# A change to a kernel

A Trainium2 kernel in Tile for eight cores. Each change is traced through the code before it is run; then its result is given, and at the end why.

## The reference

~~~python
import math
import jax, jax.numpy as jnp
from jax import lax
import numpy as np
D_MODEL = 1024
BATCH = 1
SEQ = 512
DEPTH = 1
H_A = 8
DQK_A = D_MODEL // 16
DV_A = D_MODEL // 8
QK_A = H_A * DQK_A
V_A = H_A * DV_A
CHUNK = 64
CONV_K = 4
H_B = 8
HD_B = D_MODEL // 8
W_B = H_B * HD_B
QBLK = 128
D_FF = 4 * D_MODEL
EPS = 1e-6
IN_SIZES = (QK_A, QK_A, V_A, V_A, H_A, H_A, W_B, W_B, W_B, D_MODEL, D_MODEL)
IN_COLS = sum(IN_SIZES)
kernel_name = "hybrid_mlstm_stickbreaking_block"
def rms_norm(x, g):
    xf = x.astype(jnp.float32)
    y = xf * lax.rsqrt(jnp.mean(xf * xf, axis=-1, keepdims=True) + EPS)
    return (y * g.astype(jnp.float32)).astype(x.dtype)
def head_rms_norm(x, g):
    xf = x.astype(jnp.float32)
    y = xf * lax.rsqrt(jnp.mean(xf * xf, axis=-1, keepdims=True) + EPS)
    return y * g.astype(jnp.float32)
def causal_conv(x, w):
    S = x.shape[1]
    xp = jnp.pad(x, ((0, 0), (CONV_K - 1, 0), (0, 0)))
    y = xp[:, 0:S] * w[0]
    for j in range(1, CONV_K):
        y = y + xp[:, j:j + S] * w[j]
    return y
def mlstm_chunkwise(q, k, v, i_pre, f_pre):
    B, S, H, _ = q.shape
    NC = S // CHUNK
    to_chunks = lambda a: jnp.moveaxis(a.astype(jnp.float32).reshape(B, NC, CHUNK, H, -1), 3, 1)
    q = to_chunks(q)
    k = to_chunks(k) * (DQK_A ** -0.5)
    v = to_chunks(v)
    gate = lambda a: jnp.moveaxis(a.astype(jnp.float32).reshape(B, NC, CHUNK, H), 3, 1)
    logf = jax.nn.log_sigmoid(gate(f_pre))
    ig = gate(i_pre)
    b = jnp.cumsum(logf, axis=-1)
    b_last = b[..., -1]
    a = b_last[..., None] - b + ig
    m_loc = jnp.max(a, axis=-1)
    w = jnp.exp(a - m_loc[..., None])
    S_loc = jnp.einsum('bhcs,bhcsk,bhcsv->bhckv', w, k, v)
    n_loc = jnp.einsum('bhcs,bhcsk->bhck', w, k)
    def step(carry, inp):
        S_prev, n_prev, m_prev = carry
        S_l, n_l, m_l, bl = inp
        m_new = jnp.maximum(bl + m_prev, m_l)
        sp = jnp.exp(bl + m_prev - m_new)
        sl = jnp.exp(m_l - m_new)
        S_new = sp[..., None, None] * S_prev + sl[..., None, None] * S_l
        n_new = sp[..., None] * n_prev + sl[..., None] * n_l
        return (S_new, n_new, m_new), (S_prev, n_prev, m_prev)
    init = (jnp.zeros_like(S_loc[:, :, 0]), jnp.zeros_like(n_loc[:, :, 0]), jnp.zeros_like(m_loc[:, :, 0]))
    xs = (jnp.moveaxis(S_loc, 2, 0), jnp.moveaxis(n_loc, 2, 0), jnp.moveaxis(m_loc, 2, 0), jnp.moveaxis(b_last, 2, 0))
    _, (S0, n0, m0) = lax.scan(step, init, xs)
    S0 = jnp.moveaxis(S0, 0, 2)
    n0 = jnp.moveaxis(n0, 0, 2)
    m0 = jnp.moveaxis(m0, 0, 2)
    causal = jnp.tril(jnp.ones((CHUNK, CHUNK), dtype=bool))
    D = jnp.where(causal, b[..., :, None] - b[..., None, :] + ig[..., None, :], -jnp.inf)
    b_inter = b + m0[..., None]
    m_t = jnp.maximum(b_inter, jnp.max(D, axis=-1))
    P = jnp.exp(D - m_t[..., None]) * jnp.einsum('bhctk,bhcsk->bhcts', q, k)
    inter = jnp.exp(b_inter - m_t)
    num = jnp.einsum('bhcts,bhcsv->bhctv', P, v) + inter[..., None] * jnp.einsum('bhctk,bhckv->bhctv', q, S0)
    den = jnp.sum(P, axis=-1) + inter * jnp.einsum('bhctk,bhck->bhct', q, n0)
    h = num / jnp.maximum(jnp.abs(den), jnp.exp(-m_t))[..., None]
    return jnp.moveaxis(h, 1, 3).reshape(B, S, H, DV_A)
def stick_breaking(q, k, v):
    S = q.shape[1]
    scale = HD_B ** -0.5
    outs = []
    for blk in range(S // QBLK):
        t0, t1 = blk * QBLK, (blk + 1) * QBLK
        z = jnp.einsum('bqhd,bshd->bhqs', q[:, t0:t1], k[:, :t1]) * scale
        t_idx = t0 + jnp.arange(QBLK)
        s_idx = jnp.arange(t1)
        strict = s_idx[None, :] < t_idx[:, None]
        log_keep = jnp.where(strict, jax.nn.log_sigmoid(-z), 0.0)
        suffix = lax.cumsum(log_keep, axis=3, reverse=True) - log_keep
        A = jnp.where(strict, jnp.exp(jax.nn.log_sigmoid(z) + suffix), 0.0)
        outs.append(jnp.einsum('bhqs,bshd->bqhd', A, v[:, :t1]))
    return jnp.concatenate(outs, axis=1)
def setup_float32(seed: int = 0) -> dict:
    key = jax.random.key(0)
    ks = jax.random.split(key, 15)
    n = jax.random.normal
    f32 = jnp.float32
    x = n(ks[0], (BATCH, SEQ, D_MODEL), f32)
    norm_mix_g = 1.0 + 0.1 * n(ks[1], (DEPTH, D_MODEL), f32)
    w_in = n(ks[2], (DEPTH, D_MODEL, IN_COLS), f32) * D_MODEL ** -0.5
    b_if = jnp.concatenate([0.5 * n(ks[3], (DEPTH, H_A), f32),
                            3.0 + 0.5 * n(ks[4], (DEPTH, H_A), f32)], axis=-1)
    b_gate = 0.02 * n(ks[5], (DEPTH, 2 * D_MODEL), f32)
    conv_w = n(ks[6], (DEPTH, CONV_K, 2 * QK_A), f32) * CONV_K ** -0.5
    mlstm_norm_g = 1.0 + 0.1 * n(ks[7], (DEPTH, V_A), f32)
    sb_q_norm_g = 1.0 + 0.1 * n(ks[8], (DEPTH, HD_B), f32)
    sb_k_norm_g = 1.0 + 0.1 * n(ks[9], (DEPTH, HD_B), f32)
    w_out = n(ks[10], (DEPTH, D_MODEL, D_MODEL), f32) * D_MODEL ** -0.5
    norm_mlp_g = 1.0 + 0.1 * n(ks[11], (DEPTH, D_MODEL), f32)
    w_up = n(ks[12], (DEPTH, D_MODEL, D_FF), f32) * D_MODEL ** -0.5
    w_down = n(ks[13], (DEPTH, D_FF, D_MODEL), f32) * D_FF ** -0.5
    return {"x": x, "norm_mix_g": norm_mix_g, "w_in": w_in, "b_if": b_if, "b_gate": b_gate,
            "conv_w": conv_w, "mlstm_norm_g": mlstm_norm_g, "sb_q_norm_g": sb_q_norm_g,
            "sb_k_norm_g": sb_k_norm_g, "w_out": w_out, "norm_mlp_g": norm_mlp_g,
            "w_up": w_up, "w_down": w_down}
def reference_float32(x, norm_mix_g, w_in, b_if, b_gate, conv_w, mlstm_norm_g, sb_q_norm_g, sb_k_norm_g,
              w_out, norm_mlp_g, w_up, w_down):
    B, S, _ = x.shape
    split_idx = np.cumsum(IN_SIZES)[:-1].tolist()
    for l in range(DEPTH):
        h = rms_norm(x, norm_mix_g[l])
        p = h @ w_in[l]
        q_a, k_a, v_a, o_a, i_a, f_a, q_b, k_b, v_b, g_a, g_b = jnp.split(p, split_idx, axis=-1)
        qk_a = jax.nn.silu(causal_conv(jnp.concatenate([q_a, k_a], axis=-1), conv_w[l]))
        q_a, k_a = qk_a[..., :QK_A], qk_a[..., QK_A:]
        i_pre = i_a.astype(jnp.float32) + b_if[l, :H_A].astype(jnp.float32)
        f_pre = f_a.astype(jnp.float32) + b_if[l, H_A:].astype(jnp.float32)
        h_a = mlstm_chunkwise(q_a.reshape(B, S, H_A, DQK_A), k_a.reshape(B, S, H_A, DQK_A),
                              v_a.reshape(B, S, H_A, DV_A), i_pre, f_pre)
        h_a = head_rms_norm(h_a, mlstm_norm_g[l].reshape(H_A, DV_A)).reshape(B, S, V_A)
        y_a = jax.nn.sigmoid(o_a.astype(jnp.float32)) * h_a
        qn = head_rms_norm(q_b.reshape(B, S, H_B, HD_B), sb_q_norm_g[l])
        kn = head_rms_norm(k_b.reshape(B, S, H_B, HD_B), sb_k_norm_g[l])
        y_b = stick_breaking(qn, kn, v_b.reshape(B, S, H_B, HD_B).astype(jnp.float32)).reshape(B, S, W_B)
        gates = jax.nn.sigmoid(jnp.concatenate([g_a, g_b], axis=-1).astype(jnp.float32)
                               + b_gate[l].astype(jnp.float32))
        y = gates[..., :D_MODEL] * y_a + gates[..., D_MODEL:] * y_b
        x = x + y.astype(x.dtype) @ w_out[l]
        h2 = rms_norm(x, norm_mlp_g[l])
        x = x + jnp.square(jax.nn.relu(h2 @ w_up[l])) @ w_down[l]
    return x
_drawn_inputs = setup_float32
def setup_float32(seed=0):
    import zlib
    import numpy as np
    out = dict(_drawn_inputs(seed))
    spreads = {}
    factors = {'b_gate': 8.0, 'sb_q_norm_g': 3.372, 'sb_k_norm_g': 3.151}
    for name, (base, spread) in spreads.items():
        noise = np.random.default_rng([zlib.crc32(name.encode()), seed]).standard_normal(out[name].shape)
        drawn = base * np.exp(spread * noise) if base else spread * noise
        out[name] = __import__('jax').numpy.asarray(drawn.astype(out[name].dtype))
    for name, factor in factors.items():
        out[name] = (out[name] * factor).astype(out[name].dtype)
    return out
def setup_inputs():
    return {k: jnp.asarray(v).astype(jnp.bfloat16) for k, v in setup_float32(0).items()}
def reference(**inputs):
    out = reference_float32(**{k: v.astype(jnp.float32) for k, v in inputs.items()})
    return jax.tree.map(lambda v: v.astype(jnp.bfloat16), out)
~~~

## The kernel

This version passes the check below. Lines that stand in the diff are not repeated here, as marked.

~~~python
import math
from concourse import bass, mybir
BF = mybir.dt.bfloat16
F32 = mybir.dt.float32
AF = mybir.ActivationFunctionType
OP = mybir.AluOpType
GROUPS = [list(range(8))]
AX = ("core_a", "core_b", "hbm")
EPS = 1e-6
BIG = 1.0e30
def input_shard_spec():
    return {
        "mlstm_norm_g": (None, AX),
        "w_up": (None, None, "hbm"),
        "w_down": (None, "hbm", None),
    }
def bc(ap, shape):
    return ap.to_broadcast(shape)
def kernel(tc, ins, outs):
    nc = tc.nc
    PE, ACT, DVE, GP, SP = nc.tensor, nc.scalar, nc.vector, nc.gpsimd, nc.sync
    x_d = ins["x"][0]
# ... lines 23 to 69 stand in the diff
            SP.dma_start(out=wout[:, k:k + 2], in_=wo_v[:, k:k + 2])
        wup = S([128, 8, 2048], BF, "wup")
        wu_v = ins["w_up"][0].rearrange("(k p) c -> p k c", p=128)
        for f in range(0, 2048, 256):
            SP.dma_start(out=wup[:, :, f:f + 256], in_=wu_v[:, :, f:f + 256])
        wdn = S([128, 16, 1024], BF, "wdn")
        wd_v = ins["w_down"][0].rearrange("(k p) c -> p k c", p=128)
# ... lines 77 to 298 stand in the diff
        for h in range(2):
            DVE.tensor_tensor(ysv[:, :, h, :], t1[:].rearrange("p (g t) -> p g t", g=4), t2[:].rearrange("p (g t) -> p g t", g=4), op=OP.add)
        with tc.collective(replica_groups=GROUPS, shared_outs=[yrecv[:]], sems=1) as cc:
            (r,) = cc.sems
            inc = cc.remote_dma_broadcast_einops(yrecv[:], ysend[:], remote_sem=r, rearrange="R p S f -> S p R f")
            cc.wait_inc(r, inc, acquire=[yrecv[:]])
# ... lines 305 to 366 stand in the diff
~~~

## The check

Each version is built for the chip and then run in the instruction-level simulator with its race detector on. The run must end, and the outputs must be finite and agree with the reference within bounds. A version can fail by a data race, a semaphore race, a deadlock, NaN or inf, wrong values, a read of memory that it has not written, or a refusal by the build. The simulator fills memory that was never written with NaN and refuses most reads of bytes that still belong to an earlier tile. Tile gives a tile its slot at its first write; tiles of one tag take their slots in the order in which the code first writes them, while other ready work may be reordered; a deadlock over slots is found when the kernel is built. The race detector takes semaphore waits and drains, with what follows from them, as order. Queue order serves between TensorE's matmuls and transposes, except in the row-tile case below; on another engine it does not order a compute instruction's write after an earlier compute instruction's read, whatever the distance. It also counts as data races, when nothing orders them, two engines on one PSUM bank and 32-partition quadrant, reads included; two matmuls from different row tiles of one tiling mode into one bank and quadrant; and two Pool instructions in which different Q7 cores both read or both write the same 16 partitions, the cores being counted from each operand's start partition. A wait on an engine's compute instruction covers its earlier compute instructions. Most reads of SBUF or PSUM bytes last written under another tensor's name are refused, padding included.

## Change 1, to the kernel above

~~~diff
--- before.py
+++ after.py
@@ -23,47 +23,35 @@
     w_in = ins["w_in"][0].rearrange("(k p) c -> p k c", p=128)
     out = outs[0][0]
     pid = SP.partition_id()
+    gpid = GP.partition_id()
     with (
         tc.sbuf_pool(name="sb", bufs=1) as sb,
         tc.psum_pool(name="ps", bufs=1) as psp,
     ):
         def S(shape, dt, name, tag=None):
             return sb.tile(shape, dt, name=name, tag=tag or name)
-        def P(shape, name, dt=F32):
-            return psp.tile(shape, dt, name=name, tag="bank", bufs=8)
+        def P(shape, name, b):
+            return psp.tile(shape, F32, name=name, tag="b%d" % b, bufs=1)
         x_sb = S([128, 4, 1024], BF, "x_sb")
         for i in range(4):
             SP.dma_start(out=x_sb[:, i, :], in_=x_d[i * 128:(i + 1) * 128, :])
-        vrow = S([32, 128], BF, "vrow")
-        GP.memset(vrow[:], 0.0)
-        ACT.dma_start(out=vrow[0:8, :], in_=ins["norm_mix_g"][0].rearrange("(k p) -> k p", p=128))
-        wtok = S([128, 8, 512], BF, "wtok")
+        vrow1 = S([8, 128], BF, "vrow1")
+        ACT.dma_start(out=vrow1[:], in_=ins["norm_mix_g"][0].rearrange("(k p) -> k p", p=128))
+        wtok = S([128, 8, 514], BF, "wtok")
         wfe = S([128, 8, 512], BF, "wfe")
-        wgt = S([128, 8, 2], BF, "wgt")
+        w16 = S([128, 8, 16], BF, "w16")
         def wload(dst, off):
             SP.dma_start(out=dst, in_=w_in[:, :, bass.ds(pid * 128 + off, 128)])
         wload(wtok[:, :, 256:384], 3088)
+        SP.dma_start(out=w16[:], in_=w_in[:, :, 3072:3088])
         wload(wtok[:, :, 384:512], 4112)
-        for t in range(2):
-            SP.dma_start(out=wgt[:, :, t:t + 1], in_=w_in[:, :, bass.ds(pid + 3072 + 8 * t, 1)])
-        bif = S([128, 2], BF, "bif")
-        SP.dma_start(out=bif[:], in_=ins["b_if"][:, :].rearrange("o (t h) -> o t h", t=2)[:, :, bass.ds(pid, 1)].rearrange("o t h -> o (t h)").to_broadcast([128, 2]))
+        SP.dma_start(out=wfe[:, :, 0:64], in_=w_in[:, :, bass.ds(pid * 64, 64)])
+        SP.dma_start(out=wfe[:, :, 64:128], in_=w_in[:, :, bass.ds(pid * 64 + 512, 64)])
         wload(wtok[:, :, 0:128], 1024)
         wload(wtok[:, :, 128:256], 5136)
-        SP.dma_start(out=wfe[:, :, 0:64], in_=w_in[:, :, bass.ds(pid * 64, 64)])
-        SP.dma_start(out=wfe[:, :, 64:128], in_=w_in[:, :, bass.ds(pid * 64 + 512, 64)])
-        ACT.dma_start(out=vrow[8:16, :], in_=ins["norm_mlp_g"][0].rearrange("(k p) -> k p", p=128))
-        ACT.dma_start(out=vrow[16:17, :], in_=ins["mlstm_norm_g"][:, :])
-        ACT.dma_start(out=vrow[17:18, :], in_=ins["sb_q_norm_g"][:, :])
-        ACT.dma_start(out=vrow[18:19, :], in_=ins["sb_k_norm_g"][:, :])
-        SP.dma_start(out=vrow[19:21, :], in_=ins["b_gate"][0].rearrange("(t c) -> t c", t=2)[:, bass.ds(pid * 128, 128)])
-        SP.dma_start(out=vrow[21:25, 0:64], in_=ins["conv_w"][0][:, bass.ds(pid * 64, 64)])
-        SP.dma_start(out=vrow[21:25, 64:128], in_=ins["conv_w"][0][:, bass.ds(pid * 64 + 512, 64)])
         wload(wfe[:, :, 128:256], 2048)
         wload(wfe[:, :, 256:384], 6160)
         wload(wfe[:, :, 384:512], 7184)
-        x_own = S([128, 1024], BF, "x_own")
-        SP.dma_start(out=x_own[:], in_=x_d[bass.ds(nc.s_assert_within(pid >> 1, 0, 3) * 128, 128), :])
         wout = S([128, 8, 1024], BF, "wout")
         wo_v = ins["w_out"][0].rearrange("(k p) c -> p k c", p=128)
         for k in range(0, 8, 2):
@@ -77,222 +65,269 @@
         for c in range(0, 1024, 256):
             for k in range(0, 16, 8):
                 SP.dma_start(out=wdn[:, k:k + 8, c:c + 256], in_=wd_v[:, k:k + 8, c:c + 256])
+        ones_b = S([128, 128], BF, "ones_b")
+        DVE.memset(ones_b[:], 1.0)
+        negh = S([128, 8], F32, "negh")
+        DVE.memset(negh[:], -0.5)
+        zer = S([128, 512], F32, "zer")
+        DVE.memset(zer[:], 0.0)
+        vrow2 = S([32, 128], BF, "vrow2")
+        DVE.memset(vrow2[:], 0.0)
         ones_f = S([128, 128], F32, "ones_f")
-        GP.memset(ones_f[:], 1.0)
+        DVE.memset(ones_f[:], 1.0)
+        negones = S([128, 128], BF, "negones")
+        DVE.memset(negones[:], -1.0)
+        vaug = S([128, 4, 129], BF, "vaug")
+        DVE.memset(vaug[:, :, 128:129], 1.0)
+        qkp = S([128, 515], BF, "qkp")
+        DVE.memset(qkp[:, 0:3], 0.0)
+        warm = S([128, 512], BF, "warm")
+        DVE.memset(warm[:], 0.0)
+        ident = S([128, 128], BF, "ident")
+        GP.affine_select(out=ident[:], in_=ones_b[:], pattern=[[-1, 128]], compare_op=OP.is_equal, fill=0.0, base=0, channel_multiplier=1)
+        bif = S([128, 2], BF, "bif")
+        GP.dma_start(out=vrow2[17:18, :], in_=ins["sb_q_norm_g"][:, :])
+        GP.dma_start(out=vrow2[18:19, :], in_=ins["sb_k_norm_g"][:, :])
+        GP.dma_start(out=vrow2[8:16, :], in_=ins["norm_mlp_g"][0].rearrange("(k p) -> k p", p=128))
+        GP.dma_start(out=vrow2[16:17, :], in_=ins["mlstm_norm_g"][:, :])
+        GP.dma_start(out=bif[:], in_=ins["b_if"][:, :].rearrange("o (t h) -> o t h", t=2)[:, :, bass.ds(gpid, 1)].rearrange("o t h -> o (t h)").to_broadcast([128, 2]))
+        GP.dma_start(out=vrow2[19:21, :], in_=ins["b_gate"][0].rearrange("(t c) -> t c", t=2)[:, bass.ds(gpid * 128, 128)])
+        GP.dma_start(out=vrow2[21:25, 0:64], in_=ins["conv_w"][0][:, bass.ds(gpid * 64, 64)])
+        GP.dma_start(out=vrow2[21:25, 64:128], in_=ins["conv_w"][0][:, bass.ds(gpid * 64 + 512, 64)])
+        junk = S([128, 1024], BF, "junk")
+        junk2 = S([128, 128], BF, "junk2")
+        ACT.activation(out=junk2[:, 0:8], in_=negh[:], func=AF.Softplus)
+        def warmup(n, b, cols=512):
+            wp = P([128, 512], "warm_ps", b)
+            for _ in range(n):
+                PE.matmul(wp[:, 0:cols], lhsT=warm[:, 0:128], rhs=warm[:, 0:cols], start=True, stop=True)
+        warmup(7, 7)
+        vp1 = P([128, 8], "vp1", 6)
+        PE.matmul(vp1[:], lhsT=vrow1[:], rhs=ident[0:8, 0:8], start=True, stop=True)
+        vc1 = S([128, 8], F32, "vc1")
+        DVE.tensor_copy(vc1[:], vp1[:])
+        hT = S([128, 8, 512], BF, "hT")
+        ss = S([128, 4], F32, "ss")
+        rx = S([128, 4], F32, "rx")
+        vb = S([128, 4, 128], BF, "vb")
+        qkn = S([128, 4, 2, 128], BF, "qkn")
+        gts = S([128, 4, 2], F32, "gts")
+        ssq = S([128, 4, 2], F32, "ssq")
+        rq = S([128, 4, 2], F32, "rq")
+        qkT = S([128, 2, 512], BF, "qkT")
+        gqk = S([128, 2], F32, "gqk")
+        vc = S([128, 32], F32, "vc")
+        dgx = S([128, 4, 128], BF, "dgx")
+        qkT_ps = {}
+        pqs = {}
+        def xnorm(i):
+            ACT.activation(out=junk[:], in_=x_sb[:, i, :], func=AF.Square, scale=1.0 / 32, accum_out=ss[:, i:i + 1])
+            GP.tensor_scalar(rx[:, i:i + 1], ss[:, i:i + 1], EPS, None, op0=OP.add)
+            GP.tensor_tensor(rx[:, i:i + 1], rx[:, i:i + 1], negh[:, 0:1], op=OP.pow)
+            DVE.tensor_scalar(dgx[:, i, :], ident[:], rx[:, i:i + 1], None, op0=OP.mult)
+        def xtrans(i):
+            for hf in range(2):
+                tp = P([128, 4, 128], "tp", hf)
+                for kk in range(4):
+                    k = hf * 4 + kk
+                    PE.matmul(tp[:, kk, :], lhsT=x_sb[:, i, k * 128:(k + 1) * 128], rhs=dgx[:, i, :], start=True, stop=True)
+                dst = hT[:, hf * 4:hf * 4 + 4, i * 128:(i + 1) * 128]
+                DVE.tensor_tensor(dst, tp[:], bc(vc1[:, hf * 4:hf * 4 + 4].unsqueeze(2), [128, 4, 128]), op=OP.mult)
+        def qkproj(i):
+            ts = slice(i * 128, (i + 1) * 128)
+            pq = P([128, 258], "pq", 2 + i % 2)
+            pqs[i] = pq
+            for k in range(8):
+                PE.matmul(pq[:], lhsT=hT[:, k, ts], rhs=wtok[:, k, 256:514], start=(k == 0), stop=(k == 7))
+            for t in range(2):
+                ACT.activation(out=junk2[:], in_=pq[:, t * 128:(t + 1) * 128], func=AF.Square, scale=128.0 ** -0.5, accum_out=ssq[:, i, t:t + 1])
+            GP.tensor_scalar(rq[:, i, :], ssq[:, i, :], EPS, None, op0=OP.add)
+            GP.tensor_tensor(rq[:, i, :], rq[:, i, :], negh[:, 0:2], op=OP.pow)
+        def qkscale(i):
+            DVE.tensor_tensor(gts[:, i, :], pqs[i][:, 256:258], bif[:], op=OP.add)
+            DVE.tensor_tensor(qkn[:, i, :, :], pqs[i][:, 0:256].rearrange("p (a b) -> p a b", a=2), bc(rq[:, i, :].unsqueeze(2), [128, 2, 128]), op=OP.mult)
+        def qktrans(i):
+            if i % 2 == 0:
+                qkT_ps[i // 2] = P([128, 2, 2, 128], "qkT_ps", 4 + i // 2)
+            q = qkT_ps[i // 2]
+            for t in range(2):
+                PE.matmul(q[:, i % 2, t, :], lhsT=qkn[:, i, t, :], rhs=ident[:], start=True, stop=True)
+            DVE.tensor_tensor(qkT[:, :, i * 128:(i + 1) * 128], q[:, i % 2, :, :], bc(gqk[:].unsqueeze(2), [128, 2, 128]), op=OP.mult)
+        for i in range(4):
+            xnorm(i)
+            xtrans(i)
+            if i == 0:
+                for t in range(2):
+                    GP.tensor_copy(wtok[:, :, 512 + t:513 + t], w16[:, :, bass.ds(gpid + 8 * t, 1)])
+                u_f = S([128, 128], F32, "u_f")
+                GP.affine_select(out=u_f[:], in_=ones_f[:], pattern=[[1, 128]], compare_op=OP.is_ge, fill=0.0, base=0, channel_multiplier=-1)
+        vp = P([128, 32], "vp", 6)
+        PE.matmul(vp[:], lhsT=vrow2[:], rhs=ident[0:32, 0:32], start=True, stop=True)
+        DVE.tensor_copy(vc[:], vp[:])
+        DVE.tensor_copy(gqk[:, 0:1], vc[:, 17:18])
+        DVE.tensor_scalar(gqk[:, 1:2], vc[:, 18:19], 128.0 ** -0.5, None, op0=OP.mult)
+        qkproj(0)
+        qkproj(1)
+        qkscale(0)
+        qkproj(2)
+        qktrans(0)
+        qkscale(1)
+        qkproj(3)
+        qktrans(1)
+        qkscale(2)
         ident_f = S([128, 128], F32, "ident_f")
-        GP.affine_select(out=ident_f[:], in_=ones_f[:], pattern=[[-1, 128]], compare_op=OP.is_equal, fill=0.0, base=0, channel_multiplier=1)
-        ident = S([128, 128], BF, "ident")
-        GP.tensor_copy(ident[:], ident_f[:])
-        negh = S([128, 8], F32, "negh")
-        GP.memset(negh[:], -0.5)
-        u_f = S([128, 128], F32, "u_f")
-        GP.affine_select(out=u_f[:], in_=ones_f[:], pattern=[[1, 128]], compare_op=OP.is_ge, fill=0.0, base=0, channel_multiplier=-1)
-        negones = S([128, 128], BF, "negones")
-        GP.memset(negones[:], -1.0)
+        GP.tensor_copy(ident_f[:], ident[:])
         neg_l = S([128, 128], BF, "neg_l")
         GP.affine_select(out=neg_l[:], in_=negones[:], pattern=[[-1, 128]], compare_op=OP.is_ge, fill=0.0, base=0, channel_multiplier=1)
-        strict = S([128, 128], BF, "strict")
-        GP.affine_select(out=strict[:], in_=ones_f[:], pattern=[[1, 128]], compare_op=OP.is_gt, fill=0.0, base=0, channel_multiplier=-1)
-        zer = S([128, 512], F32, "zer")
-        GP.memset(zer[:], 0.0)
         negm = S([128, 128], BF, "negm")
         GP.affine_select(out=negm[:], in_=zer[:, 0:128], pattern=[[1, 128]], compare_op=OP.is_gt, fill=-BIG, base=0, channel_multiplier=-1)
         mbig = S([128, 128], F32, "mbig")
         GP.affine_select(out=mbig[:], in_=zer[:, 0:128], pattern=[[1, 128]], compare_op=OP.is_ge, fill=BIG, base=0, channel_multiplier=-1)
-        vp = P([128, 32], "vp")
-        PE.matmul(vp[:], lhsT=vrow[:], rhs=ident[0:32, 0:32], start=True, stop=True)
-        vcol = S([128, 32], F32, "vcol")
-        DVE.tensor_copy(vcol[:], vp[:])
-        hT = S([128, 8, 512], BF, "hT")
-        ss = S([128, 4], F32, "ss")
-        rx = S([128, 4], F32, "rx")
-        junk = S([128, 1024], BF, "junk")
-        for i in range(4):
-            ACT.activation(out=junk[:], in_=x_sb[:, i, :], func=AF.Square, accum_out=ss[:, i:i + 1])
-            GP.tensor_scalar(rx[:, i:i + 1], ss[:, i:i + 1], 1.0 / 1024, EPS, op0=OP.mult, op1=OP.add)
-            GP.tensor_tensor(rx[:, i:i + 1], rx[:, i:i + 1], negh[:, 0:1], op=OP.pow)
-            dg = sb.tile([128, 128], BF, name="dgx", tag="dgx", bufs=2)
-            DVE.tensor_scalar(dg[:], ident[:], rx[:, i:i + 1], None, op0=OP.mult)
-            for hf in range(2):
-                tp = P([128, 4, 128], "tp")
-                for kk in range(4):
-                    k = hf * 4 + kk
-                    PE.matmul(tp[:, kk, :], lhsT=x_sb[:, i, k * 128:(k + 1) * 128], rhs=dg[:], start=True, stop=True)
-                dst = hT[:, hf * 4:hf * 4 + 4, i * 128:(i + 1) * 128]
-                if hf == 0:
-                    DVE.tensor_tensor(dst, tp[:], bc(vcol[:, 0:4].unsqueeze(2), [128, 4, 128]), op=OP.mult)
-                else:
-                    for kk in range(4):
-                        ACT.activation(out=hT[:, 4 + kk, i * 128:(i + 1) * 128], in_=tp[:, kk, :], func=AF.Copy, scale=vcol[:, 4 + kk:5 + kk])
-        vaug = S([128, 4, 129], BF, "vaug")
-        GP.memset(vaug[:, :, 128:129], 1.0)
-        vb = S([128, 4, 128], BF, "vb")
-        qkn = S([128, 4, 256], BF, "qkn")
-        gts = S([128, 4, 2], F32, "gts")
-        ssq = S([128, 4, 2], F32, "ssq")
-        rq = S([128, 4, 2], F32, "rq")
-        junk2 = S([128, 128], BF, "junk2")
-        knT = S([128, 512], BF, "knT")
-        qnT = S([128, 512], BF, "qnT")
-        gk = S([128, 1], F32, "gk")
-        DVE.tensor_scalar(gk[:], vcol[:, 18:19], 128.0 ** -0.5, None, op0=OP.mult)
-        qT_ps = P([128, 512], "qT_ps")
-        kT_ps = P([128, 512], "kT_ps")
-        for i in range(4):
-            ts = slice(i * 128, (i + 1) * 128)
-            pq = P([128, 2, 128], "pq")
-            for k in range(8):
-                PE.matmul(pq[:], lhsT=hT[:, k, ts], rhs=wtok[:, k, 256:512], start=(k == 0), stop=(k == 7))
-            for t in range(2):
-                ACT.activation(out=junk2[:], in_=pq[:, t, :], func=AF.Square, accum_out=ssq[:, i, t:t + 1])
-            GP.tensor_scalar(rq[:, i, :], ssq[:, i, :], 1.0 / 128, EPS, op0=OP.mult, op1=OP.add)
-            GP.tensor_tensor(rq[:, i, :], rq[:, i, :], negh[:, 0:2], op=OP.pow)
-            for t in range(2):
-                DVE.tensor_scalar(qkn[:, i, t * 128:(t + 1) * 128], pq[:, t, :], rq[:, i, t:t + 1], None, op0=OP.mult)
-            PE.matmul(qT_ps[:, ts], lhsT=qkn[:, i, 0:128], rhs=ident[:], start=True, stop=True)
-            PE.matmul(kT_ps[:, ts], lhsT=qkn[:, i, 128:256], rhs=ident[:], start=True, stop=True)
-        DVE.tensor_scalar(qnT[:], qT_ps[:], vcol[:, 17:18], None, op0=OP.mult)
-        DVE.tensor_scalar(knT[:], kT_ps[:], gk[:], None, op0=OP.mult)
-        zp = []
-        sp = S([128, 4, 512], BF, "sp")
+        x_own = S([128, 1024], BF, "x_own")
+        GP.tensor_copy(x_own[:], x_sb[:, bass.ds(nc.s_assert_within(gpid >> 1, 0, 3), 1), :].rearrange("p a b -> p (a b)"))
+        identh = S([128, 128], BF, "identh")
+        GP.tensor_scalar(identh[:], ident_f[:], 0.5, None, op0=OP.mult)
+        dq = S([128, 4, 128], BF, "dq")
         for j in range(4):
-            z = P([128, 512], "z%d" % j)
-            zp.append(z)
-            n = 512 - 128 * j
-            PE.matmul(z[:, 0:n], lhsT=knT[:, j * 128:(j + 1) * 128], rhs=qnT[:, j * 128:512], start=True, stop=False, skip_group_check=True)
-        for i in range(4):
-            ts = slice(i * 128, (i + 1) * 128)
-            pv = P([128, 2, 128], "pv")
-            pg = P([128, 2], "pg")
-            for k in range(8):
-                PE.matmul(pv[:], lhsT=hT[:, k, ts], rhs=wtok[:, k, 0:256], start=(k == 0), stop=(k == 7))
-            for k in range(8):
-                PE.matmul(pg[:], lhsT=hT[:, k, ts], rhs=wgt[:, k, :], start=(k == 0), stop=(k == 7))
-            DVE.tensor_copy(vaug[:, i, 0:128], pv[:, 0, :])
-            ACT.activation(out=vb[:, i, :], in_=pv[:, 1, :], func=AF.Copy, scale=0.5)
-            DVE.tensor_tensor(gts[:, i, :], pg[:], bif[:], op=OP.add)
-        pqk = P([128, 512], "pqk")
+            DVE.tensor_scalar(dq[:, j, :], ident[:], vc[:, 21 + j:22 + j], None, op0=OP.mult)
+        pqk = P([128, 512], "pqk", 1)
         for k in range(8):
             PE.matmul(pqk[:], lhsT=wfe[:, k, 0:128], rhs=hT[:, k, :], start=(k == 0), stop=(k == 7))
-        qkp = S([128, 515], BF, "qkp")
-        GP.memset(qkp[:, 0:3], 0.0)
+        qktrans(2)
+        qkscale(3)
         ACT.activation(out=qkp[:, 3:515], in_=pqk[:], func=AF.Copy)
-        dq = S([128, 4, 128], BF, "dq")
-        dk = S([128, 4, 128], BF, "dk")
-        GP.memset(dk[:, :, 64:128], 0.0)
-        for j in range(4):
-            DVE.tensor_scalar(dq[:, j, :], ident[:], vcol[:, 21 + j:22 + j], None, op0=OP.mult)
-            DVE.tensor_scalar(dk[:, j, 0:64], ident[:, 64:128], vcol[:, 21 + j:22 + j], None, op0=OP.mult)
-        qk2 = S([128, 2, 512], BF, "qk2")
-        th2 = S([128, 2, 512], BF, "th2")
-        for t, d in ((0, dq), (1, dk)):
-            pc = P([128, 512], "pc")
-            for j in range(4):
-                PE.matmul(pc[:], lhsT=d[:, j, :], rhs=qkp[:, j:j + 512], start=(j == 0), stop=(j == 3))
-            ACT.activation(out=th2[:, t, :], in_=pc[:], func=AF.Tanh, scale=0.5)
-            DVE.scalar_tensor_tensor(qk2[:, t, :], in0=th2[:, t, :], scalar=1.0, in1=pc[:], op0=OP.add, op1=OP.mult)
         spf = S([128, 4], F32, "spf")
         ACT.activation(out=spf[:], in_=gts[:, :, 1], func=AF.Softplus, scale=-1.0)
+        pc = P([128, 512], "pc", 2)
         for j in range(4):
-            ACT.activation(out=sp[:, j, j * 128:512], in_=zp[j][:, 0:512 - 128 * j], func=AF.Softplus)
-        spdiag = bass_diag(sp)
-        DVE.tensor_tensor(spdiag, spdiag, bc(strict[:].unsqueeze(1), [128, 4, 128]), op=OP.mult)
-        pB = P([128, 4], "pB")
-        PE.matmul(pB[:], lhsT=u_f[:], rhs=spf[:], start=True, stop=False, skip_group_check=True)
+            PE.matmul(pc[:], lhsT=dq[:, j, :], rhs=qkp[:, j:j + 512], start=(j == 0), stop=(j == 3))
+        qktrans(3)
+        OFF = [0, 512, 1024, 896]
+        Z = [P([128, 512], "z0", 6), P([128, 512], "z1", 7), P([128, 512], "z2", 0)]
+        zv = [Z[0][:, 0:512], Z[1][:, 0:384], Z[2][:, 0:256], Z[1][:, 384:512]]
+        sp = S([128, 1280], BF, "sp")
+        at = S([128, 1280], BF, "at")
+        wt = S([128, 1280], BF, "wt")
+        pt = S([128, 1280], BF, "pt")
+        def blk(t, j, a=0, n=None):
+            return t[:, OFF[j] + a:OFF[j] + (512 - 128 * j if n is None else a + n)]
+        for j in (0, 1, 3, 2):
+            PE.matmul(zv[j], lhsT=qkT[:, 1, j * 128:(j + 1) * 128], rhs=qkT[:, 0, j * 128:512], start=True, stop=False, skip_group_check=True)
+            PE.matmul(zv[j][:, 0:128], lhsT=ident[:], rhs=negm[:], start=False, stop=False, skip_group_check=True)
+        small = Z[2]
+        pB = small[:, 256:260]
+        PE.matmul(pB, lhsT=u_f[:], rhs=spf[:], start=True, stop=False, skip_group_check=True)
         for j in range(3):
             PE.matmul(pB[:, j + 1:4], lhsT=ones_f[:], rhs=bc(spf[:, j:j + 1], [128, 3 - j]), start=False, stop=(j == 2), skip_group_check=True)
+        for a, b, z in ((0, 512, Z[0][:]), (512, 1024, Z[1][:]), (1024, 1280, Z[2][:, 0:256])):
+            ACT.activation(out=sp[:, a:b], in_=z, func=AF.Softplus)
         pb = S([128, 4], F32, "pb")
-        DVE.tensor_copy(pb[:], pB[:])
+        DVE.tensor_copy(pb[:], pB)
         cc_ = S([128, 4], F32, "c_s")
         DVE.tensor_tensor(cc_[:], gts[:, :, 0], pb[:], op=OP.add)
+        dc = S([128, 4, 128], F32, "dc")
+        DVE.tensor_tensor(dc[:], bc(ident_f[:].unsqueeze(1), [128, 4, 128]), bc(cc_[:].unsqueeze(2), [128, 4, 128]), op=OP.mult)
         c32 = S([128, 4], F32, "c32")
         DVE.tensor_scalar(c32[:], cc_[:], -math.log(32.0), None, op0=OP.add)
-        dc = S([128, 4, 128], F32, "dc")
-        for j in range(4):
-            DVE.tensor_scalar(dc[:, j, :], ident_f[:], cc_[:, j:j + 1], None, op0=OP.mult)
-        pcb = P([128, 512], "pcb")
+        def vproj(i2, b):
+            pv = P([128, 2, 256], "pv", b)
+            for ii in range(2):
+                i = i2 * 2 + ii
+                for k in range(8):
+                    PE.matmul(pv[:, ii, :], lhsT=hT[:, k, i * 128:(i + 1) * 128], rhs=wtok[:, k, 0:256], start=(k == 0), stop=(k == 7))
+            DVE.tensor_copy(vaug[:, 2 * i2:2 * i2 + 2, 0:128], pv[:, :, 0:128])
+            DVE.tensor_scalar(vb[:, 2 * i2:2 * i2 + 2, :], pv[:, :, 128:256], 0.5, None, op0=OP.mult)
+        vproj(0, 5)
+        pcb = P([128, 512], "pcb", 4)
         PE.matmul(pcb[:], lhsT=ones_f[:], rhs=dc[:].rearrange("p a b -> p (a b)"), start=True, stop=True)
         mb = S([128, 512], F32, "mb")
         DVE.tensor_tensor_scan(mb[:], pcb[:], zer[:], 0.0, op0=OP.max, op1=OP.max)
-        pmc = P([128, 4], "pmc")
-        for i in range(4):
-            PE.matmul(pmc[:, i:i + 1], lhsT=mb[0:1, i * 128:(i + 1) * 128], rhs=ones_f[0:1, 0:1], start=True, stop=True)
-        em = S([128, 4], F32, "em")
-        DVE.tensor_tensor(em[:], pb[:], pmc[:], op=OP.subtract)
+        th2 = S([128, 512], BF, "th2")
+        ACT.activation(out=th2[:], in_=pc[:], func=AF.Tanh, scale=0.5)
         mdg = S([128, 4, 128], F32, "mdg")
         DVE.tensor_tensor(mdg[:], mb[:].rearrange("p (a b) -> p a b", a=4), bc(mbig[:].unsqueeze(1), [128, 4, 128]), op=OP.add)
         for j in range(4):
             n = 512 - 128 * j
-            PE.matmul(zp[j][:, 0:128], lhsT=ident[:], rhs=negm[:], start=False, stop=False, skip_group_check=True)
-            PE.matmul(zp[j][:, 0:n], lhsT=neg_l[:], rhs=sp[:, j, j * 128:512], start=False, stop=(j == 3), skip_group_check=True)
+            PE.matmul(zv[j], lhsT=neg_l[:], rhs=blk(sp, j), start=False, stop=(j == 3), skip_group_check=True)
             for j2 in range(j + 1, 4):
-                PE.matmul(zp[j][:, (j2 - j) * 128:n], lhsT=negones[:], rhs=sp[:, j2, j2 * 128:512], start=False, stop=(j2 == 3), skip_group_check=True)
+                PE.matmul(zv[j][:, (j2 - j) * 128:n], lhsT=negones[:], rhs=blk(sp, j2), start=False, stop=(j2 == 3), skip_group_check=True)
+        pmc = small[:, 264:268]
+        for i in range(4):
+            PE.matmul(pmc[:, i:i + 1], lhsT=mb[0:1, i * 128:(i + 1) * 128], rhs=ones_f[0:1, 0:1], start=True, stop=True, skip_group_check=True)
+        em = S([128, 4], F32, "em")
+        DVE.tensor_tensor(em[:], pb[:], pmc, op=OP.subtract)
+        qk2 = S([64, 2, 512], BF, "qk2")
+        for t in range(2):
+            DVE.scalar_tensor_tensor(qk2[:, t, :], in0=th2[64 * t:64 * t + 64, :], scalar=1.0, in1=pc[64 * t:64 * t + 64, :], op0=OP.add, op1=OP.mult)
+        for j in range(4):
+            ACT.activation(out=blk(wt, j, 0, 128), in_=mdg[:, j, :], func=AF.Exp, scale=-1.0, bias=c32[:, j:j + 1])
+            if j < 3:
+                ACT.activation(out=blk(wt, j, 128, 384 - 128 * j), in_=mb[:, (j + 1) * 128:512], func=AF.Exp, scale=-1.0, bias=c32[:, j:j + 1])
         ACT.activation(out=em[:], in_=em[:], func=AF.Exp)
-        at = S([128, 4, 512], BF, "at")
-        for j in range(4):
-            ACT.activation(out=at[:, j, j * 128:512], in_=zp[j][:, 0:512 - 128 * j], func=AF.Exp)
-        wt = S([128, 4, 512], BF, "wt")
-        for j in range(4):
-            ACT.activation(out=wt[:, j, j * 128:(j + 1) * 128], in_=mdg[:, j, :], func=AF.Exp, scale=-1.0, bias=c32[:, j:j + 1])
-            if j < 3:
-                ACT.activation(out=wt[:, j, (j + 1) * 128:512], in_=mb[:, (j + 1) * 128:512], func=AF.Exp, scale=-1.0, bias=c32[:, j:j + 1])
-        yb_ps = P([128, 512], "yb_ps")
-        for j in range(4):
-            PE.matmul(yb_ps[:, j * 128:512], lhsT=vb[:, j, :], rhs=at[:, j, j * 128:512], start=(j == 0), stop=(j == 3), skip_group_check=True)
-        pt = S([128, 4, 512], BF, "pt")
-        for j in range(4):
-            n = 512 - 128 * j
-            s_ps = P([128, 512], "s_ps")
-            PE.matmul(s_ps[:, 0:n], lhsT=qk2[:, 1, j * 128:(j + 1) * 128], rhs=qk2[:, 0, j * 128:512], start=True, stop=True)
-            DVE.tensor_tensor(pt[:, j, j * 128:512], s_ps[:, 0:n], wt[:, j, j * 128:512], op=OP.mult)
-        numb = S([128, 4, 128], BF, "numb")
-        den = S([128, 4], F32, "den")
-        ssn = S([128, 4], F32, "ssn")
-        for i2 in range(2):
-            nps = P([128, 2, 256], "nps")
-            for ii in range(2):
-                i = i2 * 2 + ii
-                for j in range(i + 1):
-                    PE.matmul(nps[:, ii, 0:129], lhsT=pt[:, j, i * 128:(i + 1) * 128], rhs=vaug[:, j, :], start=(j == 0), stop=(j == i))
-                ACT.activation(out=junk2[:], in_=nps[:, ii, 0:128], func=AF.Square, accum_out=ssn[:, i:i + 1])
-            DVE.tensor_copy(numb[:, 2 * i2:2 * i2 + 2, :], nps[:, :, 0:128])
-            DVE.tensor_copy(den[:, 2 * i2:2 * i2 + 2], nps[:, :, 128:129].rearrange("p a b -> p (a b)"))
-        dd = S([128, 4], F32, "dd")
-        nden = S([128, 4], F32, "nden")
-        DVE.tensor_scalar(nden[:], den[:], -1.0, None, op0=OP.mult)
-        DVE.tensor_tensor(dd[:], den[:], nden[:], op=OP.max)
-        DVE.tensor_tensor(dd[:], dd[:], em[:], op=OP.max)
-        d2 = S([128, 4], F32, "d2")
-        DVE.scalar_tensor_tensor(d2[:], in0=dd[:], scalar=EPS, in1=dd[:], op0=OP.mult, op1=OP.mult)
-        rn = S([128, 4], F32, "rn")
-        DVE.scalar_tensor_tensor(rn[:], in0=ssn[:], scalar=1.0 / 128, in1=d2[:], op0=OP.mult, op1=OP.add)
-        GP.tensor_tensor(rn[:], rn[:], negh[:, 0:4], op=OP.pow)
-        ya_ps = P([128, 512], "ya_ps")
-        for i in range(4):
-            dgn = sb.tile([128, 128], BF, name="dgn", tag="dgn", bufs=4)
-            DVE.tensor_scalar(dgn[:], ident[:], rn[:, i:i + 1], None, op0=OP.mult)
-            PE.matmul(ya_ps[:, i * 128:(i + 1) * 128], lhsT=numb[:, i, :], rhs=dgn[:], start=True, stop=True)
-        hbias = S([128, 2], F32, "hbias")
-        DVE.tensor_scalar(hbias[:], vcol[:, 19:21], 0.5, None, op0=OP.mult)
-        g4 = S([128, 1], F32, "g4")
-        DVE.tensor_scalar(g4[:], vcol[:, 16:17], 0.25, None, op0=OP.mult)
-        tg = S([128, 3, 512], BF, "tg")
-        for t in range(3):
-            pt_ = P([128, 512], "pgate")
+        vproj(1, 1)
+        def gate(t, b):
+            pt_ = P([128, 512], "pgate", b)
             for k in range(8):
                 PE.matmul(pt_[:], lhsT=wfe[:, k, 128 * (t + 1):128 * (t + 2)], rhs=hT[:, k, :], start=(k == 0), stop=(k == 7))
             if t == 0:
                 ACT.activation(out=tg[:, 0, :], in_=pt_[:], func=AF.Tanh, scale=0.5)
             else:
                 ACT.activation(out=tg[:, t, :], in_=pt_[:], func=AF.Tanh, scale=0.5, bias=hbias[:, t - 1:t])
+        hbias = S([128, 2], F32, "hbias")
+        DVE.tensor_scalar(hbias[:], vc[:, 19:21], 0.5, None, op0=OP.mult)
+        g4 = S([128, 1], F32, "g4")
+        DVE.tensor_scalar(g4[:], vc[:, 16:17], 0.25, None, op0=OP.mult)
+        tg = S([128, 3, 512], BF, "tg")
+        s_ps = [P([128, 512], "s0", 2), P([128, 512], "s1", 3), P([128, 512], "s2", 4)]
+        sv = [s_ps[0][:, 0:512], s_ps[1][:, 0:384], s_ps[2][:, 0:256], s_ps[1][:, 384:512]]
+        for j in (0, 1, 3, 2):
+            PE.matmul(sv[j], lhsT=qk2[:, 1, j * 128:(j + 1) * 128], rhs=qk2[:, 0, j * 128:512], start=True, stop=True, skip_group_check=True)
+        for a, b, z in ((0, 512, s_ps[0][:]), (512, 1024, s_ps[1][:]), (1024, 1280, s_ps[2][:, 0:256])):
+            DVE.tensor_tensor(pt[:, a:b], z, wt[:, a:b], op=OP.mult)
+        for a, b, z in ((0, 512, Z[0][:]), (512, 1024, Z[1][:]), (1024, 1280, Z[2][:, 0:256])):
+            ACT.activation(out=at[:, a:b], in_=z, func=AF.Exp)
+        gate(0, 3)
+        numb = S([128, 4, 128], BF, "numb")
+        ssn = S([128, 4], F32, "ssn")
+        dd = S([128, 4], F32, "dd")
+        d2 = S([128, 4], F32, "d2")
+        rn = S([128, 4], F32, "rn")
+        dgn = S([128, 4, 128], BF, "dgn")
+        def num(i2, b):
+            nps = P([128, 2, 256], "nps", b)
+            sl = slice(2 * i2, 2 * i2 + 2)
+            for ii in range(2):
+                i = i2 * 2 + ii
+                for j in range(i + 1):
+                    PE.matmul(nps[:, ii, 0:129], lhsT=blk(pt, j, (i - j) * 128, 128), rhs=vaug[:, j, :], start=(j == 0), stop=(j == i))
+                ACT.activation(out=junk2[:], in_=nps[:, ii, 0:128], func=AF.Square, scale=128.0 ** -0.5, accum_out=ssn[:, i:i + 1])
+            dn_ = nps[:, :, 128:129].rearrange("p a b -> p (a b)")
+            DVE.tensor_tensor(dd[:, sl], dn_, em[:, sl], op=OP.max)
+            DVE.scalar_tensor_tensor(dd[:, sl], in0=dn_, scalar=-1.0, in1=dd[:, sl], op0=OP.mult, op1=OP.max)
+            DVE.scalar_tensor_tensor(d2[:, sl], in0=dd[:, sl], scalar=EPS, in1=dd[:, sl], op0=OP.mult, op1=OP.mult)
+            DVE.tensor_tensor(rn[:, sl], ssn[:, sl], d2[:, sl], op=OP.add)
+            GP.tensor_tensor(rn[:, sl], rn[:, sl], negh[:, 0:2], op=OP.pow)
+            DVE.tensor_copy(numb[:, sl, :], nps[:, :, 0:128])
+        num(0, 5)
+        num(1, 1)
+        gate(1, 6)
         gto = S([128, 512], BF, "gto")
         DVE.tensor_scalar(gto[:], tg[:, 0, :], 1.0, g4[:], op0=OP.add, op1=OP.mult)
+        gate(2, 7)
+        for i in range(4):
+            DVE.tensor_scalar(dgn[:, i, :], ident[:], rn[:, i:i + 1], None, op0=OP.mult)
         ga = S([128, 512], BF, "ga")
         DVE.scalar_tensor_tensor(ga[:], in0=tg[:, 1, :], scalar=1.0, in1=gto[:], op0=OP.add, op1=OP.mult)
+        yb_ps = P([128, 512], "yb_ps", 0)
+        for j in range(4):
+            PE.matmul(yb_ps[:, j * 128:512], lhsT=vb[:, j, :], rhs=blk(at, j), start=(j == 0), stop=(j == 3), skip_group_check=True)
+        ya_ps = P([128, 512], "ya_ps", 2)
+        for i in range(4):
+            PE.matmul(ya_ps[:, i * 128:(i + 1) * 128], lhsT=numb[:, i, :], rhs=dgn[:, i, :], start=True, stop=True)
         t1 = S([128, 512], BF, "t1")
         t2 = S([128, 512], BF, "t2")
+        DVE.tensor_tensor(t1[:], ya_ps[:], ga[:], op=OP.mult)
         DVE.scalar_tensor_tensor(t2[:], in0=tg[:, 2, :], scalar=1.0, in1=yb_ps[:], op0=OP.add, op1=OP.mult)
-        DVE.tensor_tensor(t1[:], ya_ps[:], ga[:], op=OP.mult)
         ysend = S([128, 8, 128], BF, "ysend")
         yrecv = S([128, 8, 128], BF, "yrecv")
         ysv = ysend[:].rearrange("p (g h) t -> p g h t", h=2)
@@ -305,62 +340,63 @@
         h2 = S([128, 8, 128], BF, "h2")
         x2b = S([128, 8, 128], BF, "x2b")
         x2s = S([128, 8, 128], BF, "x2s")
-        ones_b = S([128, 1], BF, "ones_b")
-        GP.memset(ones_b[:], 1.0)
-        identh = S([128, 128], BF, "identh")
-        GP.tensor_scalar(identh[:], ident_f[:], 0.5, None, op0=OP.mult)
+        xps = [P([128, 4, 128], "x2ps", 3), P([128, 4, 128], "x2ps", 4)]
+        for m in range(8):
+            PE.matmul(xps[m // 4][:, m % 4, :], lhsT=x_own[:, m * 128:(m + 1) * 128], rhs=ident[:], start=True, stop=False, skip_group_check=True)
+        warmup(6, 5)
         for m2 in range(2):
-            xp = P([128, 4, 128], "x2ps")
+            xp = xps[m2]
             for mm in range(4):
                 m = m2 * 4 + mm
-                PE.matmul(xp[:, mm, :], lhsT=x_own[:, m * 128:(m + 1) * 128], rhs=ident[:], start=True, stop=False, skip_group_check=True)
                 for rr in range(8):
                     PE.matmul(xp[:, mm, :], lhsT=wout[:, rr, m * 128:(m + 1) * 128], rhs=yrecv[:, rr, :], start=False, stop=(rr == 7), skip_group_check=True)
-            DVE.tensor_tensor(h2[:, 4 * m2:4 * m2 + 4, :], xp[:], bc(vcol[:, 8 + 4 * m2:12 + 4 * m2].unsqueeze(2), [128, 4, 128]), op=OP.mult)
+            DVE.tensor_tensor(h2[:, 4 * m2:4 * m2 + 4, :], xp[:], bc(vc[:, 8 + 4 * m2:12 + 4 * m2].unsqueeze(2), [128, 4, 128]), op=OP.mult)
             ACT.activation(out=x2s[:, 4 * m2:4 * m2 + 4, :], in_=xp[:], func=AF.Square)
             ACT.activation(out=x2b[:, 4 * m2:4 * m2 + 4, :], in_=xp[:], func=AF.Copy)
         uT = S([128, 16, 128], BF, "uT")
         r2 = S([128, 1], F32, "r2")
         x2h = S([128, 1024], F32, "x2h")
         for f4 in range(4):
-            up = P([128, 4, 128], "up")
-            for ff in range(4):
-                f = f4 * 4 + ff
-                for k in range(8):
-                    PE.matmul(up[:, ff, :], lhsT=wup[:, k, f * 128:(f + 1) * 128], rhs=h2[:, k, :], start=(k == 0), stop=(k == 7))
-            rl = sb.tile([128, 4, 128], BF, name="rl", tag="rl", bufs=2)
+            up = P([128, 4, 128], "up", (6, 7, 0, 1)[f4])
+            for kh in range(2):
+                for ff in range(4):
+                    f = f4 * 4 + ff
+                    for k in range(4 * kh, 4 * kh + 4):
+                        PE.matmul(up[:, ff, :], lhsT=wup[:, k, f * 128:(f + 1) * 128], rhs=h2[:, k, :], start=(k == 0), stop=(k == 7), skip_group_check=True)
+            rl = sb.tile([128, 4, 128], F32, name="rl", tag="rl", bufs=2)
             ACT.activation(out=rl[:], in_=up[:], func=AF.Relu)
             DVE.tensor_tensor(uT[:, f4 * 4:f4 * 4 + 4, :], rl[:], rl[:], op=OP.mult)
             if f4 == 0:
-                sq = P([128, 1], "sq")
+                sq = P([128, 1], "sq", 2)
                 for k in range(8):
-                    PE.matmul(sq[:], lhsT=x2s[:, k, :], rhs=ones_b[:], start=(k == 0), stop=(k == 7))
+                    PE.matmul(sq[:], lhsT=x2s[:, k, :], rhs=ones_b[:, 0:1], start=(k == 0), stop=(k == 7))
                 DVE.tensor_scalar(r2[:], sq[:], 1.0 / 1024, EPS, op0=OP.mult, op1=OP.add)
                 DVE.reciprocal(r2[:], r2[:])
                 for m2 in range(2):
-                    xt = P([128, 4, 128], "xt")
+                    xt = P([128, 4, 128], "xt", 3 + m2)
                     for mm in range(4):
                         PE.matmul(xt[:, mm, :], lhsT=x2b[:, m2 * 4 + mm, :], rhs=identh[:], start=True, stop=True)
                     ACT.activation(out=x2h[:, m2 * 512:(m2 + 1) * 512], in_=xt[:].rearrange("p a b -> p (a b)"), func=AF.Copy)
         NP = 4
         CW = 1024 // NP
         gsend = [S([128, CW], BF, "gs%d" % c) for c in range(NP)]
-        grecv = [S([128, 8, CW], BF, "gr%d" % c, tag=("sp", "at", "wt", "pt")[c]) for c in range(NP)]
+        gA = S([128, 2, 8, CW], BF, "gA", tag="wtok")
+        gB = S([128, 2, 8, CW], BF, "gB", tag="wfe")
+        grecv = [gA[:, 0], gA[:, 1], gB[:, 0], gB[:, 1]]
         outv = out.rearrange("(g p) c -> p g c", p=128)
-        for c in range(NP):
-            dn = P([128, CW], "dn")
-            for f in range(16):
-                PE.matmul(dn[:], lhsT=uT[:, f, :], rhs=wdn[:, f, c * CW:(c + 1) * CW], start=(f == 0), stop=(f == 15))
-            DVE.scalar_tensor_tensor(gsend[c][:], in0=dn[:], scalar=r2[:], in1=x2h[:, c * CW:(c + 1) * CW], op0=OP.mult, op1=OP.add)
-        with tc.collective(replica_groups=GROUPS, shared_outs=[g[:] for g in grecv], sems=NP) as cc:
-            for c in range(NP):
-                inc = cc.remote_dma_broadcast_einops(grecv[c][:], gsend[c][:], remote_sem=cc.sems[c], repeat="R p f -> S p R f")
-                cc.wait_inc(cc.sems[c], inc, acquire=[grecv[c][:]])
-        for c in range(NP):
+        def finish_piece(c):
             o = S([128, 4, CW], BF, "o%d" % c)
-            gv = grecv[c][:].rearrange("p (g h) f -> p g h f", h=2)
+            gv = grecv[c].rearrange("p (g h) f -> p g h f", h=2)
             DVE.tensor_tensor(o[:], gv[:, :, 0, :], gv[:, :, 1, :], op=OP.add)
             SP.dma_start(out=outv[:, :, c * CW:(c + 1) * CW], in_=o[:])
-def bass_diag(t):
-    base = t[:].rearrange("p a b -> p (a b)")
-    return bass.AP(tensor=base.tensor, offset=base.offset, ap=[list(base.ap[0]), [640, 4], [1, 128]])
+        with tc.collective(replica_groups=GROUPS, shared_outs=grecv, sems=NP) as cc:
+            for c in range(NP):
+                dn = P([128, CW], "dn", 2 + c)
+                for f in range(16):
+                    PE.matmul(dn[:], lhsT=uT[:, f, :], rhs=wdn[:, f, c * CW:(c + 1) * CW], start=(f == 0), stop=(f == 15))
+                DVE.scalar_tensor_tensor(gsend[c][:], in0=dn[:], scalar=r2[:], in1=x2h[:, c * CW:(c + 1) * CW], op0=OP.mult, op1=OP.add)
+                inc = cc.remote_dma_broadcast_einops(grecv[c], gsend[c][:], remote_sem=cc.sems[c], repeat="R p f -> S p R f")
+                cc.wait_inc(cc.sems[c], inc, acquire=[grecv[c]])
+                if c >= 1:
+                    finish_piece(c - 1)
+            finish_piece(NP - 1)
~~~

### Trace

1. Diff, in order.
- Setup: adds `gpid`. `P` now takes a bank `b`, tag `b0`..`b7`, `bufs=1`. `vrow` splits into `vrow1` [8,128] and `vrow2` [32,128]. `wtok` grows to 514 columns, with `w16` feeding columns 512:514.
- Constants and small loads: memsets move to DVE; `vrow2` and `bif` load from the GP queue; `warmup` adds matmuls into bank 7.
- Projection: `xnorm`, `xtrans`, `qkproj`, `qkscale`, `qktrans` on banks 0 to 5.
- Scores: four z blocks are packed into three banks. `Z[1]` holds j=1 in 0:384 and j=3 in 384:512. `Z[2]` holds j=2 in 0:256, `pB` in 256:260 and `pmc` in 264:268. `sp`, `at`, `wt`, `pt` become packed [128,1280].
- mLSTM: `qk2` becomes [64,2,512]; `pv`, `s_ps`, `num` and `gate` are rearranged.
- Output: identity matmuls of `x_own` are hoisted for all eight m. The `up` loop is split by `kh`. `rl` becomes F32. `gA`/`gB` take the `wtok`/`wfe` tags. The down projection moves into the collective block.

2. Slot order with one buffer per tag. Could a bank's next tile be written before its earlier tile's last reader appears in code?
- Bank 2: pq0, pq2, `pc`, `s0`, `ya_ps`, `sq`, `dn`0. `qkscale(0)` precedes `qkproj(2)`, `qkscale(2)` precedes `pc`, and the `qk2` reads of `pc` precede `s0`.
- Bank 3: `qkscale(1)` precedes `qkproj(3)`; `qkscale(3)` precedes `s1`; `pt` reads `s1` before `gate(0, 3)`; then `xps[0]`, `xt`, `dn`1.
- Bank 5: `qktrans(3)` precedes `vproj(0, 5)`, followed by `num(0, 5)`, warmup and `dn`3.
- Bank 0: tp, `Z[2]`, `yb_ps`, up. `at` reads `Z[2]` before `yb_ps`.
- Banks 6 and 7: `vp` is copied before z0; `at` reads Z0 and Z1 before `gate(1, 6)` and `gate(2, 7)`.
- Banks 1 and 4 run in the same manner: `qkp` reads `pqk` before `vproj(1, 1)`, and the scan reads `pcb` before `s2`.
No cycle over slots appears.

3. First-write checks on new names. `vrow1` is [8,128], loaded whole. `vrow2` is memset to zero over 32 rows, then rows 8 to 24 are loaded; rows 0 to 7 stay zero and `vc` is not read at 0:8, because `vc1` serves there. `wtok[:, :, 512+t]` is written by GP in trip i=0, before `qkproj(0)` reads 256:514. `qkp[:, 0:3]`, `vaug[:, :, 128:129]` and `warm` are memset. In `blk`, OFF = 0, 512, 1024, 896 with lengths 512, 384, 256, 128 covers 0:1280 exactly, so every packed byte is written.

4. Operand legality. `qk2[:, 1, :]` reads `th2[64:128]` and `pc[64:128]` and writes partitions 0:64; one input is SBUF and one PSUM, so the rule of one PSUM tensor input per VectorE instruction holds. In `num`, `dn_` is in PSUM while `em` and `dd` are in SBUF. GP touches only SBUF in `rq`, `rx`, `x_own` and the `wtok` copy. Matmul outputs are at most 512 fp32. `gA` needs 2·8·256·2 = 8192 bytes against `wtok`'s 8·514·2 = 8224, and `gB` fits `wfe`'s 8192.

5. Bits in `Z[1]`. Question: does packing two accumulation groups in one bank preserve the partial sums? The loop is `for j in (0, 1, 3, 2)`.
- j=1: `PE.matmul(zv[j], ..., start=True, stop=False, ...)` writes 0:384 and sets those bits; the negm matmul adds on 0:128.
- j=3: `start=True` on 384:512 of the same bank, all four quadrants. On the Trainium skill's PSUM page, a matmul that starts a group clears the written bits of the whole 2 KiB bank in the quadrants written, leaving the data. Bits 0:384 become clear.
- Softplus reads Z1 here and sees correct data, since only bits went.
- Then `PE.matmul(zv[j], lhsT=neg_l[:], rhs=blk(sp, j), start=False, ...)` for j=1 meets clear bits and overwrites 0:384.
The score z and the mask are lost for that block. Afterwards `at[:, 512:896]` is exp(−suffix) instead of exp(z − suffix), and its diagonal tile is unmasked. j=3 keeps its bits and adds properly. The values remain finite.

6. Bits in `Z[2]`. j=2 starts 0:256, then `PE.matmul(pB, lhsT=u_f[:], ..., start=True, ...)` clears the bank. `pB`'s own additions at columns 1:4, 2:4, 3:4 work. The neg_l matmul on `zv[2]` then overwrites z and mask, as in step 5. `pmc` starts come last in that bank and nothing accumulates after them, so they do no harm. Z0 holds one group and is sound. `skip_group_check=True` suppresses a check; it does not alter the `start` flag in the instruction.

7. Residual hoist. Before, each m slice ran its start and all eight `wout` additions before the next start. Now for m = 0, 1, 2, 3 each matmul into `xps[0][:, m, :]` has `start=True, stop=False`, and the additions follow only afterwards. After m=3, bits survive only for slice 3. Then mm=0, rr=0 with `start=False` finds a clear bit and overwrites `x_own`'s transpose; rr=1 to 7 add. Slices 0, 1, 2 lose x, and so do slices 4, 5, 6 of `xps[1]`. Six of the eight 128-column groups of the residual vanish. These pass through `x2b` into `x2h` and so into the output. x has unit scale, so the error is large.

8. Split `up` loop. For f4=0: kh=0 runs ff=0..3, each starting at k=0 and continuing to k=3. The start of ff=1 clears ff=0's bits, and so on; after ff=3 only slice 3 has bits set. With kh=1, k=4 has `start=False`: slices 0, 1, 2 are overwritten, so contributions of k=0..3 are lost there. Every f4 trip repeats this, so 12 of 16 `uT` tiles carry half a contraction.

9. Are other packed banks safe? `tp`, `qkT_ps`, `xt`, `s_ps` and `ya_ps` use single matmuls with start and stop, so clearing bits affects nothing. `pv` and `nps` finish slice ii=0 entirely before ii=1 starts. `yb_ps` starts with j=0 over all 512 columns and only adds afterwards.

10. Collective block. `finish_piece(c - 1)` reads `grecv[c-1]`, which trip c−1 acquired by `cc.wait_inc(...)`. All cores issue the same four broadcasts in the same order. `gsend[c]` is written by DVE before its send. No circular wait shows on the printed lines.

11. Weighing. Slot order, first writes and operand rules close. Steps 5 to 8 are certain on every schedule, because Tile keeps matmuls into one bank of one tile in code order on TensorE's queue, TensorE runs that queue's matmuls in order, and the flags are fixed. The effect raises no error and creates no NaN: overwritten data is finite and no unwritten byte is read. The residual loss of step 7 alone should exceed any tolerance. The forecast is finite but wrong outputs.

Verdict before the run: it gives wrong values (chance of passing: 22 in 100).

### Result

The version gave wrong values.

~~~text
AssertionError: relative error 2.060238e+00 > 2e-2
assert 2.060237617085572 < 0.02
~~~

## Trying a fix

Steps 5 to 8 found it: the message's relative error 2.060238e+00 > 2e-2 fits the partial sums lost in `Z[1]`, `Z[2]`, `xps` and `up`. Each bank needs one starting matmul, its first; later slices then overwrite on clear bits and keep the packing, the hoist and the `kh` split.

~~~diff
--- before.py
+++ after.py
@@ -213,9 +213,9 @@
             return t[:, OFF[j] + a:OFF[j] + (512 - 128 * j if n is None else a + n)]
         for j in (0, 1, 3, 2):
-            PE.matmul(zv[j], lhsT=qkT[:, 1, j * 128:(j + 1) * 128], rhs=qkT[:, 0, j * 128:512], start=True, stop=False, skip_group_check=True)
+            PE.matmul(zv[j], lhsT=qkT[:, 1, j * 128:(j + 1) * 128], rhs=qkT[:, 0, j * 128:512], start=(j != 3), stop=False, skip_group_check=True)
             PE.matmul(zv[j][:, 0:128], lhsT=ident[:], rhs=negm[:], start=False, stop=False, skip_group_check=True)
         small = Z[2]
         pB = small[:, 256:260]
-        PE.matmul(pB, lhsT=u_f[:], rhs=spf[:], start=True, stop=False, skip_group_check=True)
+        PE.matmul(pB, lhsT=u_f[:], rhs=spf[:], start=False, stop=False, skip_group_check=True)
         for j in range(3):
             PE.matmul(pB[:, j + 1:4], lhsT=ones_f[:], rhs=bc(spf[:, j:j + 1], [128, 3 - j]), start=False, stop=(j == 2), skip_group_check=True)
@@ -343,5 +343,5 @@
         xps = [P([128, 4, 128], "x2ps", 3), P([128, 4, 128], "x2ps", 4)]
         for m in range(8):
-            PE.matmul(xps[m // 4][:, m % 4, :], lhsT=x_own[:, m * 128:(m + 1) * 128], rhs=ident[:], start=True, stop=False, skip_group_check=True)
+            PE.matmul(xps[m // 4][:, m % 4, :], lhsT=x_own[:, m * 128:(m + 1) * 128], rhs=ident[:], start=(m % 4 == 0), stop=False, skip_group_check=True)
         warmup(6, 5)
         for m2 in range(2):
@@ -363,5 +363,5 @@
                     f = f4 * 4 + ff
                     for k in range(4 * kh, 4 * kh + 4):
-                        PE.matmul(up[:, ff, :], lhsT=wup[:, k, f * 128:(f + 1) * 128], rhs=h2[:, k, :], start=(k == 0), stop=(k == 7), skip_group_check=True)
+                        PE.matmul(up[:, ff, :], lhsT=wup[:, k, f * 128:(f + 1) * 128], rhs=h2[:, k, :], start=(ff == 0 and k == 0), stop=(k == 7), skip_group_check=True)
             rl = sb.tile([128, 4, 128], F32, name="rl", tag="rl", bufs=2)
             ACT.activation(out=rl[:], in_=up[:], func=AF.Relu)
~~~

Each shared bank now has its bits cleared once, before any partial sum exists, so every slice's first matmul overwrites and its later ones add. The late `pmc` starts follow the last addition in `Z[2]`. The risk is queue order: the starting matmul must stay ahead of the other slices, notably z2 ahead of `pB`. No tile or byte count changes. A second numerical fault could still be hidden, but the recounted packing and scales agree, so a pass is likely. Chance of passing: 80 in 100.

The patched version passed the check.

The run confirms the four start edits together; none was tested alone, and the patched version was not run on a chip. The patch cures the fault and gives up neither packing, hoist nor `kh` split. The forecast's "its bits cleared once" is false for `Z[2]`: the four `pmc` matmuls keep `start=True` and clear them again, harmlessly, after its last addition. The printed code shows no further place to mend.

## Why change 1 failed

The deciding rule is from the Trainium skill's PSUM page: a starting matmul clears the written bits of the whole 2 KiB bank in the quadrants it writes, and a matmul without start overwrites where the bit is clear.

The kernel before the change finished each `xp` and `up` slice before the next start and gave each z, and `pB`, its own bank. A chip would give wrong sums too, without an error.

The trace in hindsight. The forecast of wrong values was right, by the right cause. Steps 5 to 8 decided it and hold. Recounted: six of eight residual slices and 12 of 16 `uT` tiles hold; OFF with lengths 512, 384, 256, 128 covers 1280; `gA` is 8192 bytes against 8224.

The patched version keeps the bank order, packed layouts, operand choices and collective block, so the closings of steps 2, 3, 4, 9 and 10 stand under this check. Step 11's claim that the residual loss alone exceeds tolerance is likely, but was not run by itself.

To carry over. When a change packs groups into one PSUM bank and 32-partition quadrant or interleaves their matmuls there, list every `start=True` that reaches that bank and quadrant and check that no other group open there still has additions to come. A group may drop its start where an earlier start there has cleared its columns, with no matmul onto them since, or, on trn2, where a VectorE memset has first set its columns to 0.0; `skip_group_check=True` removes a check, not the clearing.
